# HGRN2 level score matmuls limited to the keys in use, and the conv-branch LayerNorm/SiLU tail re-split between ScalarE and VectorE

A Trainium2 kernel in raw Bass, reviewed for correctness before it was run.

## The reference

~~~python
import jax, jax.numpy as jnp
from jax import lax
import numpy as np
D_MODEL = 1024
BATCH = 1
SEQ = 512
DEPTH = 1
HGRN_HEADS = 8
HGRN_DK = 128
HGRN_DV = 128
HGRN_WIDTH = HGRN_HEADS * HGRN_DK
HGRN_CHUNK = 64
CONV_CH = D_MODEL // 2
CONV_WIDTH = 31
N_EXPERTS = 16
N_GROUPS = 4
EXPERTS_PER_GROUP = N_EXPERTS // N_GROUPS
TOP_K = 2
EXPERT_FF = 512
IN_COLS = 4 * HGRN_WIDTH + 2 * CONV_CH + 2 * D_MODEL
EPS = 1e-6
kernel_name = "hgrn2_conformer_gated_moe_adaln"
def _rmsnorm(x, g):
    xf = x.astype(jnp.float32)
    y = xf * lax.rsqrt(jnp.mean(xf * xf, axis=-1, keepdims=True) + EPS)
    return (y * g.astype(jnp.float32)).astype(x.dtype)
def _layernorm(x, g, b):
    xf = x.astype(jnp.float32)
    mu = jnp.mean(xf, axis=-1, keepdims=True)
    var = jnp.mean(jnp.square(xf - mu), axis=-1, keepdims=True)
    y = (xf - mu) * lax.rsqrt(var + EPS)
    return (y * g.astype(jnp.float32) + b.astype(jnp.float32)).astype(x.dtype)
def _modulate(h, shift, scale):
    return h * (1.0 + scale[:, None, :]) + shift[:, None, :]
def _hgrn2_chunkwise(q, k, v, log_f):
    B, S, H, DK = q.shape
    DV = v.shape[-1]
    N, C = S // HGRN_CHUNK, HGRN_CHUNK
    def to_chunks(t):
        return t.astype(jnp.float32).reshape(B, N, C, H, t.shape[-1]).transpose(1, 0, 3, 2, 4)
    qc, kc, vc = to_chunks(q), to_chunks(k), to_chunks(v)
    bc = jnp.cumsum(to_chunks(log_f), axis=-2)
    causal = jnp.tril(jnp.ones((C, C), dtype=bool))[:, :, None]
    def step(state, inp):
        q_, k_, v_, b_ = inp
        diff = b_[:, :, :, None, :] - b_[:, :, None, :, :]
        decay = jnp.where(causal, jnp.exp(jnp.where(causal, diff, 0.0)), 0.0)
        scores = jnp.einsum('bhtk,bhsk,bhtsk->bhts', q_, k_, decay)
        o_intra = jnp.einsum('bhts,bhsv->bhtv', scores, v_)
        o_inter = jnp.einsum('bhtk,bhkv->bhtv', q_ * jnp.exp(b_), state)
        b_last = b_[:, :, -1, :]
        k_dec = k_ * jnp.exp(b_last[:, :, None, :] - b_)
        new_state = jnp.exp(b_last)[..., None] * state + jnp.einsum('bhsk,bhsv->bhkv', k_dec, v_)
        return new_state, o_intra + o_inter
    state0 = jnp.zeros((B, H, DK, DV), jnp.float32)
    _, out = lax.scan(step, state0, (qc, kc, vc, bc))
    return out.transpose(1, 0, 3, 2, 4).reshape(B, S, H, DV).astype(v.dtype)
def _token_mixer(h, w_in, lb, onorm_g, w_o_hgrn, conv_w, conv_b, ln_g, ln_b, w_o_conv, w_out):
    B, S, _ = h.shape
    proj = h @ w_in
    cuts = [HGRN_WIDTH, 2 * HGRN_WIDTH, 3 * HGRN_WIDTH, 4 * HGRN_WIDTH,
            4 * HGRN_WIDTH + CONV_CH, 4 * HGRN_WIDTH + 2 * CONV_CH,
            4 * HGRN_WIDTH + 2 * CONV_CH + D_MODEL]
    q, fz, i, og, ca, cb, gate_a, gate_b = jnp.split(proj, cuts, axis=-1)
    f = lb + (1.0 - lb) * jax.nn.sigmoid(fz.astype(jnp.float32))
    log_f = jnp.log(f)
    k = (1.0 - f).astype(h.dtype)
    hs = (B, S, HGRN_HEADS, HGRN_DK)
    o = _hgrn2_chunkwise((q * (HGRN_DK ** -0.5)).reshape(hs), k.reshape(hs),
                         jax.nn.silu(i).reshape(B, S, HGRN_HEADS, HGRN_DV), log_f.reshape(hs))
    o = _rmsnorm(o, onorm_g).reshape(B, S, HGRN_HEADS * HGRN_DV) * jax.nn.silu(og)
    y_a = o @ w_o_hgrn
    u = ca * jax.nn.sigmoid(cb)
    kern = conv_w.astype(u.dtype).reshape(CONV_WIDTH, 1, CONV_CH)
    u = lax.conv_general_dilated(u, kern, window_strides=(1,), padding=[(CONV_WIDTH - 1, 0)],
                                 dimension_numbers=('NWC', 'WIO', 'NWC'),
                                 feature_group_count=CONV_CH) + conv_b
    u = jax.nn.silu(_layernorm(u, ln_g, ln_b))
    y_b = u @ w_o_conv
    merged = jax.nn.sigmoid(gate_a) * y_a + jax.nn.sigmoid(gate_b) * y_b
    return merged @ w_out
def _moe(h, w_router, router_bias, w_gate, w_up, w_down):
    B, S, D = h.shape
    T = B * S
    hf = h.reshape(T, D)
    scores = jax.nn.sigmoid((hf @ w_router).astype(jnp.float32))
    sel = scores + router_bias.astype(jnp.float32)
    grp = sel.reshape(T, N_GROUPS, EXPERTS_PER_GROUP)
    group_score = lax.top_k(grp, 2)[0].sum(-1)
    g_idx = jnp.argmax(group_score, axis=-1)
    in_grp = jnp.take_along_axis(grp, g_idx[:, None, None], axis=1)[:, 0]
    _, loc = lax.top_k(in_grp, TOP_K)
    e_idx = g_idx[:, None] * EXPERTS_PER_GROUP + loc
    w = jnp.take_along_axis(scores, e_idx, axis=1)
    w = w / jnp.sum(w, axis=-1, keepdims=True)
    comb = jnp.einsum('tk,tke->te', w, jax.nn.one_hot(e_idx, N_EXPERTS, dtype=jnp.float32)).astype(h.dtype)
    y = jnp.zeros_like(hf)
    for e in range(N_EXPERTS):
        a = jax.nn.silu(hf @ w_gate[e]) * (hf @ w_up[e])
        y = y + comb[:, e:e + 1] * (a @ w_down[e])
    return y.reshape(B, S, D)
def setup_inputs(seed: int = 0) -> dict:
    key = jax.random.key(seed)
    ks = jax.random.split(key, 24)
    f32 = jnp.float32
    def nrm(k, shape, scale):
        return jax.random.normal(k, shape, f32) * scale
    H_DV = HGRN_HEADS * HGRN_DV
    return {
        "x": nrm(ks[0], (BATCH, SEQ, D_MODEL), 1.0),
        "c": nrm(ks[1], (BATCH, D_MODEL), 1.0),
        "w_ada": nrm(ks[2], (DEPTH, D_MODEL, 6 * D_MODEL), 0.5 * D_MODEL ** -0.5),
        "b_ada": nrm(ks[3], (DEPTH, 6 * D_MODEL), 0.02),
        "norm_mix_g": 1.0 + nrm(ks[4], (DEPTH, D_MODEL), 0.02),
        "w_in": nrm(ks[5], (DEPTH, D_MODEL, IN_COLS), D_MODEL ** -0.5),
        "hgrn_lb_logits": nrm(ks[6], (DEPTH, HGRN_WIDTH), 0.5),
        "hgrn_onorm_g": 1.0 + nrm(ks[7], (DEPTH, HGRN_HEADS, HGRN_DV), 0.02),
        "w_o_hgrn": nrm(ks[8], (DEPTH, H_DV, D_MODEL), H_DV ** -0.5),
        "conv_w": nrm(ks[9], (DEPTH, CONV_WIDTH, CONV_CH), CONV_WIDTH ** -0.5),
        "conv_b": nrm(ks[10], (DEPTH, CONV_CH), 0.02),
        "conv_ln_g": 1.0 + nrm(ks[11], (DEPTH, CONV_CH), 0.02),
        "conv_ln_b": nrm(ks[12], (DEPTH, CONV_CH), 0.02),
        "w_o_conv": nrm(ks[13], (DEPTH, CONV_CH, D_MODEL), CONV_CH ** -0.5),
        "w_out": nrm(ks[14], (DEPTH, D_MODEL, D_MODEL), D_MODEL ** -0.5),
        "norm_ffn_g": 1.0 + nrm(ks[15], (DEPTH, D_MODEL), 0.02),
        "w_router": nrm(ks[16], (D_MODEL, N_EXPERTS), D_MODEL ** -0.5),
        "router_bias": nrm(ks[17], (N_EXPERTS,), 0.01),
        "w_gate_e": nrm(ks[18], (DEPTH, N_EXPERTS, D_MODEL, EXPERT_FF), D_MODEL ** -0.5),
        "w_up_e": nrm(ks[19], (DEPTH, N_EXPERTS, D_MODEL, EXPERT_FF), D_MODEL ** -0.5),
        "w_down_e": nrm(ks[20], (DEPTH, N_EXPERTS, EXPERT_FF, D_MODEL), EXPERT_FF ** -0.5),
        "final_norm_g": 1.0 + nrm(ks[21], (D_MODEL,), 0.02),
    }
def reference(x, c, w_ada, b_ada, norm_mix_g, w_in, hgrn_lb_logits, hgrn_onorm_g, w_o_hgrn,
              conv_w, conv_b, conv_ln_g, conv_ln_b, w_o_conv, w_out, norm_ffn_g,
              w_router, router_bias, w_gate_e, w_up_e, w_down_e, final_norm_g):
    p = jax.nn.softmax(hgrn_lb_logits.astype(jnp.float32), axis=0)
    lower_bounds = jnp.cumsum(p, axis=0) - p[0:1]
    c_act = jax.nn.silu(c)
    for l in range(DEPTH):
        mod = c_act @ w_ada[l] + b_ada[l]
        sh1, sc1, g1, sh2, sc2, g2 = jnp.split(mod, 6, axis=-1)
        h = _modulate(_rmsnorm(x, norm_mix_g[l]), sh1, sc1)
        x = x + g1[:, None, :] * _token_mixer(h, w_in[l], lower_bounds[l], hgrn_onorm_g[l], w_o_hgrn[l],
                                              conv_w[l], conv_b[l], conv_ln_g[l], conv_ln_b[l],
                                              w_o_conv[l], w_out[l])
        h = _modulate(_rmsnorm(x, norm_ffn_g[l]), sh2, sc2)
        x = x + g2[:, None, :] * _moe(h, w_router, router_bias, w_gate_e[l], w_up_e[l], w_down_e[l])
    return _rmsnorm(x, final_norm_g)
_drawn_inputs = setup_inputs
def setup_inputs(seed=0):
    import zlib
    import numpy as np
    out = dict(_drawn_inputs(seed))
    spreads = {}
    factors = {'norm_mix_g': 4.899,
     'hgrn_onorm_g': 22.958,
     'conv_b': 34.136,
     'conv_ln_g': 51.424,
     'conv_ln_b': 64.0,
     'final_norm_g': 7.608,
     'norm_ffn_g': 8.0,
     'router_bias': 8.0}
    for name, (base, spread) in spreads.items():
        noise = np.random.default_rng([zlib.crc32(name.encode()), seed]).standard_normal(out[name].shape)
        drawn = base * np.exp(spread * noise) if base else spread * noise
        out[name] = __import__('jax').numpy.asarray(drawn.astype(out[name].dtype))
    for name, factor in factors.items():
        out[name] = (out[name] * factor).astype(out[name].dtype)
    return out
~~~

## The kernel before

This version passed the check below.

Parts that the change does not touch are left out, as marked.

~~~python
from contextlib import ExitStack
import concourse.bass as bass
from concourse import mybir
import numpy as np
F32 = mybir.dt.float32
F32R = mybir.dt.float32r
I32 = mybir.dt.int32
ACT = mybir.ActivationFunctionType
ALU = mybir.AluOpType
AX = mybir.AxisListType
P = 128
T = 512
D = 1024
KT = D // P
TT = T // P
QH = 4
DK = 128
QSCALE = DK ** -0.5
CC = 512
CT = CC // P
CW = 31
PADW = CW - 1
NE = 16
FF = 512
EPS = 1e-6
CHW = 256
NUNIT = QH * TT
NLEV = 7
NJ = 24
NPAIR = 2 * T
PADIDX = 1 << 14
C_C, C_BADA, C_GMIX, C_LB, C_ON = 0, 8, 24, 32, 40
C_CW, C_CB, C_LG, C_LB2, C_WR = 48, 48 + CT * CW, 52 + CT * CW, 56 + CT * CW, 60 + CT * CW
C_ALL = C_WR + KT * NE
K_ID, K_ONE, K_MD, K_MC, K_MV, K_TRI, K_IO = 0, 128, 256, 384, 512, 640, 768
K_W4, K_VAL = K_IO + P, K_IO + P + 4
K_ALL = K_VAL + 2 * TT
ADA_DVE = (4, 1, 2, 3, 7)
# ... lines 39 to 51 left out
def trunk_kernel(nc, xT, x, cols, consts, masks, w_ada, b_ada_row, w_in, w_o_hgrn, w_o_conv,
# ... lines 53 to 65 left out
    with ctx:
# ... lines 67 to 75 left out
        for r, n in (("HT", 32768), ("WRAW", 16384), ("WS", 32768), ("F", 8192), ("K", 8192),
                     ("Q", 8192), ("V", 8192), ("TOT", 8192), ("OG", 8192), ("DG", 8192),
                     ("ST", 8192), ("UACC", 4 * CT * (T + PADW) + 8192), ("CS", 16384),
                     ("ON0", 16384), ("COLS", 4 * C_ALL), ("CONST", 4 * K_ALL),
                     ("MASK", 4 * NLEV * 64), ("TMP", 4096), ("RST", 2048), ("SMALL", 1024)):
# ... lines 81 to 86 left out
        f_t = at("f_t", "F", [P, QH, T])
        k_t = at("k_t", "K", [P, QH, T])
        q_t = at("q_t", "Q", [P, QH, T])
        v_t = at("v_t", "V", [P, TT, QH * DK])
# ... lines 91 to 99 left out
        for l in range(1, NLEV + 1):
            tot.append(at(f"tot{l}", "TOT", [P, 2048 >> l], F32, off[l]))
        u_t = at("u_t", "UACC", [P, CT, T + PADW])
        usq = at("usq", "UACC", [P, CT, T])
        acc = at("acc", "UACC", [P, CT, T], F32, 4 * CT * (T + PADW))
        cs_hi = at("cs_hi", "CS", [P, CT, T], F32R)
        cs_lo = at("cs_lo", "CS", [P, CT, T], F32R, 8192)
        xt_t = at("xt_t", "ON0", [P, KT, T])
        xsq = at("xsq", "CS", [P, KT, T])
        ada_c = at("ada_c", "UACC", [P, 8, CHW], F32, 4 * CT * (T + PADW))
        ada_w = [at(f"ada_w{i}", r, [P, KT, CHW]) for i, r in
                 enumerate(("F", "K", "Q", "V", "TOT", "OG", "DG", "ST"))]
# ... lines 112 to 122 left out
        gffn = at("gffn", "TMP", [P, D])
        cols_t = at("cols_t", "COLS", [P, C_ALL])
        con_t = at("con_t", "CONST", [P, K_ALL])
        mask_t = at("mask_t", "MASK", [P, NLEV * 64], I32)
# ... lines 127 to 165 left out
        proj = ctx.enter_context(nc.psum_tensor("proj", [P, 2, 512], F32))
        pp = ctx.enter_context(nc.psum_tensor("pp", [P, 1024], F32))
        ha = ctx.enter_context(nc.psum_tensor("ha", [P, 4, 512], F32))
# ... lines 169 to 174 left out
        sem = lambda name: ctx.enter_context(nc.semaphore(name))
# ... lines 176 to 222 left out
        s_l1 = sem("ln_pe")
        s_ld = sem("ln_dve")
        s_la = sem("ln_act")
        s_ch = sem("cs_hi_done")
        s_cl = sem("cs_lo_done")
# ... lines 228 to 300 left out
        SLOT = {}
# ... lines 302 to 311 left out
        O_NORM, O_SPLIT = {}, {}
# ... lines 313 to 318 left out
        POOL_SPLITS = [steps[at_step[z]][2] + 1 for z in (("q", 4), ("q", 6), ("gb", 4), ("gb", 6))]
# ... lines 320 to 322 left out
        for (s0, s1), n in taps.items():
            for q in range(s0, s1):
                total_taps += n
                conv_upto[q] = total_taps
        assert total_taps == CW * CT
        merged_steps = [at_step[("ya", i)] for i in range(8)]
        ADA_AT = [51, 53, 55] + [q for q in range(at_step[("ga", 0)], at_step[("ya", 7)] + 1) if q % 4 != 3]
# ... lines 330 to 356 left out
        NCH = len(chunks)
        @block.sync
        def _(sp):
            sp.dma_start(cols_t[:, :], cols).then_inc(s_par, 16)
            sp.dma_start(con_t[:, :], consts).then_inc(s_par, 16)
            sp.dma_start(xt_t[:, :, :], xT.rearrange("(k p) t -> p k t", p=P)).then_inc(s_xt, 16)
# ... lines 363 to 430 left out
        def _(pe):
            def mm3(outap, a_hi, a_lo, b_hi, b_lo, first, last):
                pe.matmul(outap, a_hi, b_hi, start=first, stop=False)
                pe.matmul(outap, a_hi, b_lo, start=False, stop=False)
                return pe.matmul(outap, a_lo, b_hi, start=False, stop=last)
            pe.wait_ge(s_par, 16 * 2)
            for k in range(KT):
                pe.wait_ge(s_xsq, k + 1)
                mm = pe.matmul(pp[:, 0:T], mean_d, xsq[:, k, :], start=(k == 0), stop=(k == KT - 1))
            mm.then_inc(s_p0, 1)
            pe.wait_ge(s_ca, 1)
            for pc in (0, 4, 5, 1, 6, 2, 3, 7):
                if pc not in ADA_DVE:
                    pe.wait_ge(s_ada[pc], 16)
                else:
                    pe.wait_ge(s_ac[pc], KT)
                for j in (2 * pc, 2 * pc + 1):
                    cs = slice(P * (j % 2), P * (j % 2) + P)
                    dst = ha[:, pc % 4, 2 * (pc // 4) + j % 2:2 * (pc // 4) + j % 2 + 1]
                    if pc not in ADA_DVE:
                        for k in range(KT):
                            mm = pe.matmul(dst, ada_w[pc][:, k, cs], cact[:, k:k + 1],
                                           start=(k == 0), stop=(k == KT - 1))
                    else:
                        mm = pe.matmul(dst, ada_c[:, pc, cs], ones[:, 0:1], start=True, stop=True)
                if pc in (4, 1, 2, 7):
                    mm.then_inc(s_p0, 1)
            def level(qd, l):
                if l == 0:
                    for h in range(QH):
                        evacuated(pe, at_step[("q", 4 * qd + h)])
                    pe.wait_ge(s_dg, 4 * qd + 4)
                    if qd == 0:
                        pe.wait_ge(s_sq0, 1)
                    for u in range(NUNIT):
                        mm = pe.matmul(pp[:, u:u + 1], dg_t[:, u // TT, P * (u % TT):P * (u % TT) + P],
                                       ones[:, 0:1], start=True, stop=True)
                    mm.then_inc(s_lvl, 1)
                    return
                m = 1 << (l - 1)
                pe.wait_ge(s_st, 8 * qd + l)
                if l > 1:
                    pe.wait_ge(s_qu, NLEV * qd + l - 1)
                    pe.wait_ge(s_ku, NLEV * qd + l - 1)
                else:
                    pe.wait_ge(s_k, 4 * qd + 4)
                for u in range(NUNIT):
                    h, c = u // TT, u % TT
                    mm = pe.matmul(pp[:, 64 * u:64 * u + 64], k_t[:, h, P * c:P * c + P],
                                   tblk(q_t[:, h, P * c:P * c + P], m, 1), start=True, stop=True)
                mm.then_inc(s_lvl, 1)
            def quad_part(what, qd):
                if what == "x1":
                    pe.wait_ge(s_ku, NLEV * (qd + 1))
                    pe.wait_ge(s_md, 12)
                    if qd:
                        pe.wait_ge(s_rt, 1)
                    for c in range(3):
                        for h in range(QH):
                            mm = pe.transpose(ha[:, c, P * h:P * h + P], k_t[:, h, P * c:P * c + P], ident)
                    mm.then_inc(s_x1, 1)
                elif what == "x2":
                    pe.wait_ge(s_kd, qd + 1)
                    for i in range(4):
                        evacuated(pe, at_step[("iv", 4 * qd + i)])
                    for c in range(3):
                        for h in range(QH):
                            mm = pe.matmul(ha[:, c, P * h:P * h + P], kd_t[:, QH * c + h, :],
                                           v_t[:, c, DK * h:DK * h + DK], start=True, stop=True)
                    mm.then_inc(s_x2, 1)
                elif what == "x3":
                    pe.wait_ge(s_ss, 5 * (qd + 1))
                    pe.wait_ge(s_st, 8 * (qd + 1))
                    pe.wait_ge(s_qu, NLEV * (qd + 1))
                    for h in range(QH):
                        for c in range(TT):
                            o = ha[:, h, P * c:P * c + P]
                            mm = pe.matmul(o, v_t[:, c, DK * h:DK * h + DK], st_t[:, TT * h + c, :],
                                           start=True, stop=(c == 0))
                            if c:
                                mm = pe.matmul(o, ss_t[:, c - 1, DK * h:DK * h + DK],
                                               q_t[:, h, P * c:P * c + P], start=False, stop=True)
                    mm.then_inc(s_x3, 1)
                else:
                    pe.wait_ge(s_oc, 2 * (qd + 1))
                    for h in range(QH):
                        mm = pe.matmul(ha[:, h, :], mean_v, osq[:, h, :], start=True, stop=True)
                    mm.then_inc(s_x4, 1)
            def layernorm_part(n):
                if n == 0:
                    pe.wait_ge(s_cv, CW * CT)
                    pe.wait_ge(s_st, 16)
                else:
                    pe.wait_ge(s_la, 1)
                for ct in range(CT):
                    mm = pe.matmul(pp[:, 512 * n:512 * n + 512], mean_c, (usq if n else acc)[:, ct, :],
                                   start=(ct == 0), stop=(ct == CT - 1))
                mm.then_inc(s_l1, 1)
            def rows_part(n):
# ... lines 530 to 538 left out
            for s, (kind, tile, n, t) in enumerate(steps):
# ... lines 540 to 554 left out
                else:
                    kk = CT if kind == "yb" else KT
                    for k in range(kk):
                        if s == 0:
# ... lines 559 to 591 left out
            def logits(tt):
                pe.wait_ge(s_h2c, tt + 1)
                for k in range(KT):
                    mm = pe.matmul(pp[0:NE, P * tt:P * tt + P], cols_t[:, C_WR + NE * k:C_WR + NE * k + NE],
                                   h2T[:, k, P * tt:P * tt + P], start=(k == 0), stop=(k == KT - 1))
                return mm
# ... lines 598 to 606 left out
            for tt in range(TT):
                mm = pe.transpose(pp[:, 512 + NE * tt:512 + NE * tt + NE], sc_T[:, P * tt:P * tt + P], ident[0:NE, 0:NE])
            mm.then_inc(s_sT, 1)
            pe.wait_ge(s_dv, 1)
            chosen = rt[:, 20, :]
            pe.matmul(pp[:, 576:640], tri, chosen, start=True, stop=False)
            for t2 in range(TT - 1):
                for tt in range(t2 + 1, TT):
                    pe.matmul(pp[:, 576 + NE * tt:576 + NE * tt + NE], ones, chosen[:, NE * t2:NE * t2 + NE],
                              start=False, stop=(t2 == TT - 2))
            pe.matmul(pp[:, 640:704], ones, chosen, start=True, stop=True).then_inc(s_rk, 1)
            for c in range(2 * TT):
                pe.wait_ge(s_oh1, c + 1)
                mm = pe.matmul(pp[:, 704:704 + NJ], slot1[:, c, :], job1[:, c, :], start=(c == 0), stop=(c == 2 * TT - 1))
            mm.then_inc(s_ix, 1)
            gate_ps, up_ps = proj[:, 0, :], proj[:, 1, :]
            def tokens(i, first=False):
# ... lines 624 to 628 left out
                for k in range(KT):
                    mm = pe.transpose(pp[:, P * k:P * k + P], xg[:, P * k:P * k + P], ident)
                mm.then_inc(s_xp, 1)
            def half(i, c, ps):
# ... lines 633 to 693 left out
        def _(act):
            act.wait_ge(s_par, 16 * 2)
            act.activation(cact[:, :], cols_t[:, C_C:C_C + 8], ACT.Sigmoid).then_inc(s_cs, 1)
            act.wait_ge(s_xt, 16)
            for k in range(KT):
                act.activation(xsq[:, k, :], xt_t[:, k, :], ACT.Square).then_inc(s_xsq, 1)
            act.wait_ge(s_eps, 1)
            act.wait_ge(s_p0, 1)
            act.activation(rst[:, :], pp[:, 0:T], ACT.Sqrt, bias=eps_c[:, 0:1]).then_inc(s_sq0, 1)
            def load_table(func, n):
                if n:
# ... lines 705 to 712 left out
            for k in range(KT):
                act.wait_ge(s_md, 3 * (k // 2) + 3)
                act.wait_ge(s_rdone, k // 4 + 1)
                act.activation(h_hi[:, k, :], xt_t[:, k, :], ACT.Identity, scale=mod1[:, 8 + k:9 + k],
                               bias=mod1[:, k:k + 1]).then_inc(s_hh, 1)
            def evacuate(s, kind, tile, n, t):
                bank = proj[:, s % 2, :]
                if kind == "cb":
                    tile_ready(act, s)
                    act.activation(acc[:, tile, :], bank, ACT.Sigmoid).then_inc(s_free[s % 2], 1)
                elif kind == "fz":
                    tile_ready(act, s)
                    if tile >= QH:
                        act.wait_ge(s_qu, 1)
                        act.wait_ge(s_ku, 1)
                        act.wait_ge(s_tot, 1)
                    act.activation(f_t[:, tile % QH, :], bank, ACT.Sigmoid).then_inc(s_free[s % 2], 1)
                elif kind in ("iv", "og"):
                    tile_ready(act, s)
                    before = [q for q in tmp_no if tmp_no[q] == tmp_no[s] - 2]
                    if before:
                        evacuated(act, before[0])
                    act.activation(tmp[:, tmp_no[s] % 2, :], bank, ACT.Sigmoid).then_inc(s_sig, 1)
                elif kind == "gb":
                    tile_ready(act, s)
# ... lines 738 to 741 left out
                    else:
                        act.wait_ge(s_x1, 2)
                    act.activation(mb_t[tile // 4][:, tile % 4, :], bank, ACT.Sigmoid).then_inc(s_free[s % 2], 1)
                elif kind == "ga":
                    tile_ready(act, s)
                    if tile < 2:
                        evacuated(act, [q for q in tmp_no if tmp_no[q] == tmp_no[s] - 2][0])
                    else:
                        act.wait_ge(s_ml, tile - 1)
                    act.activation(tmp[:, tmp_no[s] % 2, :], bank, ACT.Sigmoid).then_inc(s_free[s % 2], 1)
                elif kind == "ya":
                    act.wait_ge(s_mp, tile + 1)
# ... lines 754 to 761 left out
                    for j in range(2):
                        tt, q = 2 * t + j, 2 * tile + j
                        if q >= 8:
                            act.wait_ge(s_xs, q - 7)
                        act.activation(fsq[:, CHW * (q % 4):CHW * (q % 4) + CHW] if q % 8 < 4 else
                                       fsq2[:, CHW * (q % 4):CHW * (q % 4) + CHW],
                                       x2_t[:, tt, CHW * (tile // 2):CHW * (tile // 2) + CHW], ACT.Square,
                                       accum_out=nsq[:, tt, tile // 2:tile // 2 + 1]).then_inc(s_xs, 1)
            def o_split(qd, h):
                act.wait_ge(s_oo, QH * qd + h + 1)
                if qd:
                    act.wait_ge(s_x3, 2)
                act.activation(on_hi[qd][:, h, :], o_t[:, h, :], ACT.Copy).then_inc(s_oh, 1)
            def ada_load(g):
                wa = w_ada[0].rearrange("(k p) n -> p k n", p=P)
                if g >= 2:
                    act.wait_ge(s_aa, 8 * (g - 1))
                else:
                    act.wait_ge(s_ol, 2 * QH)
                for pc in range(2):
                    col = 2 * D + CHW * (2 * (g // 2) + pc)
                    kk = slice(4 * (g % 2), 4 * (g % 2) + 4)
                    act.dma_start(ada_p[pc][:, kk, :], wa[:, kk, col:col + CHW]).then_inc(s_ap[g % 2], 16)
            def item(what):
                if what[0] == "x1":
                    act.wait_ge(s_x1, what[1] + 1)
                    act.activation(kd_t[:, :, :].rearrange("p a b -> p (a b)"),
                                   ha[:, 0:3, :].rearrange("p a b -> p (a b)"), ACT.Copy).then_inc(s_kd, 1)
                elif what[0] == "x3":
                    act.wait_ge(s_x3, what[1] + 1)
                    act.activation(o_t[:, :, :], ha[:, :, :], ACT.Copy).then_inc(s_oc, 1)
                    act.activation(osq[:, :, :], ha[:, :, :], ACT.Square).then_inc(s_oc, 1)
                elif what[0] == "x4":
                    act.wait_ge(s_x4, what[1] + 1)
                    act.activation(osq[:, :, :], ha[:, :, :], ACT.Sqrt, bias=eps_c[:, 0:1]).then_inc(s_rt, 1)
                elif what == ("ln", 0):
                    act.wait_ge(s_ld, 1)
                    act.activation(usq[:, :, :], acc[:, :, :], ACT.Square).then_inc(s_la, 1)
                elif what == ("ln", 1):
                    act.wait_ge(s_l1, 2)
                    act.wait_ge(s_rdone, 2)
                    act.activation(rst[:, :], pp[:, 512:1024], ACT.Sqrt, bias=eps_c[:, 0:1]).then_inc(s_la, 1)
                    for ct in range(CT):
                        act.wait_ge(s_ld, 3 + ct)
                        act.activation(usq[:, ct, :], acc[:, ct, :], ACT.Identity,
                                       scale=cols_t[:, C_LG + ct:C_LG + ct + 1],
                                       bias=cols_t[:, C_LB2 + ct:C_LB2 + ct + 1]).then_inc(s_la, 1)
                        act.wait_ge(s_la, 3 + 2 * ct)
                        act.activation(acc[:, ct, :], usq[:, ct, :], ACT.Sigmoid).then_inc(s_la, 1)
                    for ct in range(CT):
                        act.wait_ge(s_cz, ct + 1)
                        if ct == 0:
                            act.wait_ge(s_p0, 1)
                        act.activation(cs_hi[:, ct, :], acc[:, ct, :], ACT.Copy).then_inc(s_ch, 1)
                elif what[0] == "row":
                    act.wait_ge(s_ar, what[1] + 1)
                    act.activation(rows[:, 2 * what[1]:2 * what[1] + 2, :].rearrange("p a (b n) -> p (a b) n", b=2),
                                   ha[:, :, :], ACT.Copy).then_inc(s_rw, 1)
            for s, (kind, tile, n, t) in enumerate(steps):
                if kind == "wo" and tile == 1:
                    load_table(ACT.Sqrt, 0)
                if t == 0 and n + 1 < NCH:
                    split_hi(n + 1)
                for qd, h in O_SPLIT.get(s, ()):
                    o_split(qd, h)
                evacuate(s, kind, tile, n, t)
                for what in SLOT.get(s, ()):
                    item(what)
                for g in range(16):
                    if s == (ADA_AT[g - 2] if g >= 2 else 48):
                        ada_load(g)
            act.wait_ge(s_nr, 1)
            act.activation(nst[:, 4:8], nst[:, 0:4], ACT.Sqrt, scale=1.0 / D, bias=eps_c[:, 0:1]).then_inc(s_xs, 1)
            load_table(ACT.Sigmoid, 1)
            def esplit(j, c, first=False):
                src = expert_raw(act, j, c)
                if not first:
                    act.wait_ge(s_eu[c], j)
                act.activation(e_hi[c][:, :], src[:, :], ACT.Copy).then_inc(s_hg if c < 4 else s_hd, 1)
            def h2T_copy(tt):
                act.wait_ge(s_h2p, tt + 1)
                act.activation(h2T[:, :, P * tt:P * tt + P],
                               ha[:, 2 * (tt % 2):2 * (tt % 2) + 2, :].rearrange("p a (k n) -> p (a k) n", n=P),
                               ACT.Copy).then_inc(s_h2c, 1)
            act.wait_ge(s_tile, len(steps))
            esplit(0, 0, True)
            h2T_copy(0)
            h2T_copy(1)
            esplit(0, 1, True)
            h2T_copy(2)
            h2T_copy(3)
            esplit(0, 2, True)
            act.wait_ge(s_lg, 1)
            act.activation(sc_T[:, :], pp[0:NE, 0:T], ACT.Sigmoid).then_inc(s_sc, 1)
            load_table(ACT.Silu, 2)
            esplit(0, 3, True)
# ... lines 858 to 864 left out
            def tokens_hi(i, first=False):
                act.wait_ge(s_xp, i + 1)
                if not first:
                    act.wait_ge(s_eu[3], i)
                act.activation(he_hi[:, :], pp[:, :], ACT.Copy).then_inc(s_heh, 1)
            def act_hi(i, first=False):
                act.wait_ge(s_ad, i + 1)
# ... lines 872 to 904 left out
        def _(dve):
            dve.memset(eps_c[:, :], EPS).then_inc(s_eps, 1)
            dve.memset(u_t[:, :, 0:PADW], 0.0).then_inc(s_pad, 1)
            dve.wait_ge(s_par, 16 * 2)
            dve.tensor_tensor(lbc[:, 0:8], cols_t[:, C_LB:C_LB + 8], cols_t[:, C_LB:C_LB + 8],
                              ALU.subtract).then_inc(s_lb, 1)
            dve.wait_ge(s_lb, 1)
# ... lines 912 to 916 left out
            dve.wait_ge(s_cs, 1)
            dve.tensor_tensor(cact[:, :], cact[:, :], cols_t[:, C_C:C_C + 8], ALU.mult).then_inc(s_ca, 1)
            def ada_first(*pieces):
                for k in range(KT):
# ... lines 921 to 941 left out
            def mod_columns(i):
                dve.wait_ge(s_p0, i + 2)
                for n, q in enumerate((2 * i, 8 + 2 * i)):
                    dve.tensor_tensor(mod1[:, q:q + 2], ha[:, i, 2 * n:2 * n + 2], cols_t[:, C_BADA + q:C_BADA + q + 2],
                                      ALU.add).then_inc(s_md, 1)
                dve.wait_ge(s_md, 3 * i + 2)
                dve.scalar_tensor_tensor(mod1[:, 8 + 2 * i:10 + 2 * i], mod1[:, 8 + 2 * i:10 + 2 * i], 1.0,
                                         cols_t[:, C_GMIX + 2 * i:C_GMIX + 2 * i + 2],
                                         ALU.add, ALU.mult).then_inc(s_md, 1)
            def h_low(k):
# ... lines 952 to 966 left out
            def evacuate(s, kind, tile, n, t):
# ... lines 968 to 970 left out
                if kind == "ca":
                    evacuated(dve, at_step[("cb", tile)])
                    tile_ready(dve, s)
                    if tile == 0:
                        dve.wait_ge(s_pad, 1)
                    dve.tensor_tensor(u_t[:, tile, PADW:], bank, acc[:, tile, :], ALU.mult).then_inc(free, 1)
                elif kind == "fz":
                    evacuated(dve, s)
                    dve.tensor_scalar(f_t[:, h, :], f_t[:, h, :], lbc[:, 8 + tile:9 + tile],
                                      lbc[:, tile:tile + 1], ALU.mult, ALU.add).then_inc(s_fd, 1)
                elif kind == "q":
                    tile_ready(dve, s)
                    dve.wait_ge(s_k, tile + 1)
                    if qd:
                        dve.wait_ge(s_x3, 1)
                    dve.scalar_tensor_tensor(dg_t[:, h, :], bank, QSCALE, k_t[:, h, :],
                                             ALU.mult, ALU.mult).then_inc(s_dg, 1)
                    dve.scalar_tensor_tensor(q_t[:, h, :], bank, QSCALE, f_t[:, h, :],
# ... lines 989 to 1048 left out
            def conv(upto):
                while conv_at[0] < min(upto, CW * CT):
                    i = conv_at[0]
                    w, ct = i // CT, i % CT
                    src = u_t[:, ct, w:w + T]
                    tap = cols_t[:, C_CW + CW * ct + w:C_CW + CW * ct + w + 1]
                    if w == 0:
                        evacuated(dve, at_step[("ca", ct)])
                        dve.tensor_scalar(acc[:, ct, :], src, tap, cols_t[:, C_CB + ct:C_CB + ct + 1],
                                          ALU.mult, ALU.add).then_inc(s_cv, 1)
                    else:
                        dve.wait_ge(s_cv, i - CT + 1)
                        dve.scalar_tensor_tensor(acc[:, ct, :], src, tap, acc[:, ct, :],
                                                 ALU.mult, ALU.add).then_inc(s_cv, 1)
                    conv_at[0] += 1
            def item(what):
                if what[0] == "lev" and what[2] == 0:
# ... lines 1066 to 1069 left out
                    dve.tensor_tensor(st_t[:, :, :], ident.rearrange("p (o n) -> p o n", o=1).broadcast_to([P, NUNIT, P]),
                                      pp[:, 0:NUNIT].rearrange("p (u o) -> p u o", o=1).broadcast_to([P, NUNIT, P]),
                                      ALU.mult).then_inc(s_st, 1)
                elif what[0] == "lev":
                    qd, l = what[1], what[2]
                    m = 1 << (l - 1)
                    dve.wait_ge(s_lvl, 8 * qd + l + 1)
                    dve.wait_ge(s_st, 8 * qd + l)
                    dst = st_t[:, :, :].rearrange("p u (b two m) -> p u b two m", two=2, m=m)[:, :, :, 1, :]
                    if l == 1 and qd == 0:
                        dve.wait_ge(s_par2, 16)
                    msk = mask_t[:, 64 * (l - 1):64 * l].rearrange("p (o b m) -> p o b m", o=1, m=m)
                    dve.copy_predicated(dst, msk.broadcast_to([P, NUNIT, 64 // m, m]),
                                        pp[:, :].rearrange("p (u b m) -> p u b m", u=NUNIT, m=m)).then_inc(s_st, 1)
                    if l == 1:
                        dve.wait_ge(s_fd, 4 * qd + 4)
                    else:
                        dve.wait_ge(s_tot, NLEV * qd + l - 1)
                        dve.wait_ge(s_qu, NLEV * qd + l - 1)
                    qv = tblk(q_t[:, :, :].rearrange("p h t -> p (h t)"), m, 1)
                    tv = flat(tot[l - 1]).rearrange("p (b two) -> p b two", two=2)[:, :, 0:1]
                    dve.tensor_tensor(qv, qv, tv.broadcast_to([P, 1024 // m, m]), ALU.mult).then_inc(s_qu, 1)
                elif what[0] == "x2":
                    qd = what[1]
                    dve.wait_ge(s_x2, qd + 1)
                    dve.tensor_copy(ss_t[:, 0, :], ha[:, 0, :]).then_inc(s_ss, 1)
                    for c in (1, 2):
                        dec = tot[NLEV][:, :].rearrange("p (h c) -> p h c", c=TT)[:, :, c:c + 1]
                        dve.wait_ge(s_ss, 5 * qd + 2 * c - 1)
                        dve.tensor_tensor(ss_t[:, c, :].rearrange("p (h n) -> p h n", h=QH),
                                          ss_t[:, c - 1, :].rearrange("p (h n) -> p h n", h=QH),
                                          dec.broadcast_to([P, QH, DK]), ALU.mult).then_inc(s_ss, 1)
                        dve.wait_ge(s_ss, 5 * qd + 2 * c)
                        dve.tensor_tensor(ss_t[:, c, :], ss_t[:, c, :], ha[:, c, :], ALU.add).then_inc(s_ss, 1)
                elif what == ("ln", 0):
                    dve.wait_ge(s_l1, 1)
                    dve.tensor_tensor(acc[:, :, :], acc[:, :, :],
                                      pp[:, 0:T].rearrange("p (o t) -> p o t", o=1).broadcast_to([P, CT, T]),
                                      ALU.subtract).then_inc(s_ld, 1)
                elif what == ("ln", 1):
                    dve.wait_ge(s_la, 2)
                    dve.reciprocal(rst[:, :], rst[:, :]).then_inc(s_ld, 1)
                    dve.wait_ge(s_ld, 2)
                    for ct in range(CT):
                        dve.tensor_tensor(acc[:, ct, :], acc[:, ct, :], rst[:, :], ALU.mult).then_inc(s_ld, 1)
                    for ct in range(CT):
                        dve.wait_ge(s_la, 4 + 2 * ct)
                        dve.tensor_tensor(acc[:, ct, :], acc[:, ct, :], usq[:, ct, :], ALU.mult).then_inc(s_cz, 1)
                    for ct in range(CT):
                        dve.wait_ge(s_ch, ct + 1)
                        dve.tensor_tensor(cs_lo[:, ct, :], acc[:, ct, :], cs_hi[:, ct, :].bitcast(F32),
                                          ALU.subtract).then_inc(s_cl, 1)
            def o_norm(qd, h):
                dve.wait_ge(s_rt, qd + 1)
                dve.reciprocal(osq[:, h, :], osq[:, h, :]).then_inc(s_or, 1)
                dve.wait_ge(s_or, 2 * QH * qd + 2 * h + 1)
                g = cols_t[:, C_ON + 4 * qd + h:C_ON + 4 * qd + h + 1]
                dve.scalar_tensor_tensor(o_t[:, h, :], o_t[:, h, :], g, osq[:, h, :],
                                         ALU.mult, ALU.mult).then_inc(s_or, 1)
            def o_lo(qd, h):
                dve.wait_ge(s_oh, QH * qd + h + 1)
                dve.tensor_tensor(on_lo[qd][:, h, :], o_t[:, h, :], on_hi[qd][:, h, :].bitcast(F32),
                                  ALU.subtract).then_inc(s_ol, 1)
            def ada_half(g):
                for k in range(4):
                    for pc in range(2):
                        col = CHW * (2 * (g // 2) + pc)
                        dst = ada_acc[:, col // D, col % D:col % D + CHW]
                        if k == 0:
                            dve.wait_ge(s_ap[g % 2], 32 * (g // 2 + 1))
                            if g == 0:
                                dve.wait_ge(s_ab, 16)
                        if g % 2 or k:
                            dve.wait_ge(s_aa, 8 * g + 2 * k - 1 + pc)
                        kk = 4 * (g % 2) + k
                        dve.scalar_tensor_tensor(dst, ada_p[pc][:, kk, :], cact[:, kk:kk + 1], dst,
                                                 ALU.mult, ALU.add).then_inc(s_aa, 1)
            def merged_lo(tile):
                dve.wait_ge(s_mh, tile + 1)
                sl = tmp[:, tmp_no[at_step[("ga", tile)]] % 2, :]
                dve.tensor_tensor(m_lo[:, tile, :], sl, m_hi[:, tile, :].bitcast(F32), ALU.subtract).then_inc(s_ml, 1)
            for s, (kind, tile, n, t) in enumerate(steps):
                if t == 0 and n + 1 < NCH and n + 1 not in POOL_SPLITS:
                    split_lo(n + 1)
                for g, at_ in enumerate(ADA_AT):
                    if at_ == s:
                        ada_half(g)
                if s - 1 in merged_steps[:-1]:
                    merged_lo(steps[s - 1][1])
                evacuate(s, kind, tile, n, t)
                for qd, h in O_NORM.get(s, ()):
# ... lines 1161 to 1203 left out
            dve.wait_ge(s_sT, 1)
            scores = pp[:, 512:512 + TT * NE]
            tt_(by_tt(r(1)), by_tt(scores), rb_t[:, :].rearrange("p (o e) -> p o e", o=1).broadcast_to([P, TT, NE]), ALU.add)
            go(dve.tensor_copy(r(0), scores))
# ... lines 1208 to 1266 left out
            cnt, nb, incl, start = [r(17, 16 * a, 16 * a + 16) for a in range(4)]
            go(dve.tensor_reduce(cnt, pp[:, 640:704].rearrange("p (a e) -> p e a", a=TT), AX.X, ALU.add))
            go(dve.tensor_copy(rank, pp[:, 576:640]))
            settle()
            go(dve.tensor_scalar(nb, cnt, float(P), 1.0, ALU.is_gt, ALU.add))
# ... lines 1272 to 1308 left out
            dve.wait_ge(s_ix, 1)
            go(dve.tensor_scalar(r(27, 0, NJ), pp[:, 704:704 + NJ], 0.0, float(PADIDX + 1), ALU.is_equal, ALU.mult))
            settle()
            go(dve.scalar_tensor_tensor(idx_s[:, :], pp[:, 704:704 + NJ], -1.0, r(27, 0, NJ), ALU.add, ALU.add))
            settle()
            dve.tensor_single_scalar(idx_g[:, :], idx_s[:, :], T - 1, ALU.bitwise_and).then_inc(s_ig, 1)
            dve.memset(nst[:, 0:1], 0.0).then_inc(s_y, 1)
            elo(0, 3)
            def tokens_lo(i):
                dve.wait_ge(s_heh, i + 1)
                dve.tensor_tensor(he_lo[:, :], pp[:, :], he_hi[:, :].bitcast(F32), ALU.subtract).then_inc(s_hel, 1)
            def product(i, first=False):
                dve.wait_ge(s_sg, i + 1)
# ... lines 1322 to 1374 left out
        def _(pool):
# ... lines 1376 to 1404 left out
            for s, (kind, tile, n, t) in enumerate(steps):
                if t == 0 and n + 1 in POOL_SPLITS:
                    split_lo(n + 1)
                if kind == "fz":
                    pool.wait_ge(s_fd, tile + 1)
                    if tile >= QH:
                        pool.wait_ge(s_x1, 1)
                    pool.tensor_scalar(k_t[:, tile % QH, :], f_t[:, tile % QH, :], -1.0, 1.0,
                                       ALU.mult, ALU.add).then_inc(s_k, 1)
                    if tile % QH == QH - 1:
                        totals(tile // QH)
                for what in SLOT.get(s, ()):
                    if what[0] == "lev" and what[2] > 0:
# ... lines 1418 to 1423 left out
                        else:
                            pool.wait_ge(s_k, 4 * qd + 4)
                        kv = tblk(k_t[:, :, :].rearrange("p h t -> p (h t)"), m, 0)
                        tv = flat(tot[l - 1]).rearrange("p (b two) -> p b two", two=2)[:, :, 1:2]
                        pool.tensor_tensor(kv, kv, tv.broadcast_to([P, 1024 // m, m]), ALU.mult).then_inc(s_ku, 1)
# ... lines 1429 to 1432 left out
                if (1, QH - 1) in O_NORM.get(s, ()):
                    pool.wait_ge(s_cl, CT)
                    pool.memset(ada_acc[:, :, :], 0.0).then_inc(s_az, 1)
            def gather(i, first=False):
# ... lines 1437 to 1479 left out
def kernel(**inputs):
# ... lines 1481 to 1485 left out
    cols = np.concatenate([
        per_channel(a["c"]), per_channel(a["b_ada"][0, :2 * D]), per_channel(a["norm_mix_g"]),
        per_channel(a["hgrn_lb_logits"][0]), per_channel(a["hgrn_onorm_g"]),
        a["conv_w"][0].T.reshape(CT, P, CW).transpose(1, 0, 2).reshape(P, CT * CW),
        per_channel(a["conv_b"]), per_channel(a["conv_ln_g"]), per_channel(a["conv_ln_b"]),
        a["w_router"].reshape(KT, P, NE).transpose(1, 0, 2).reshape(P, KT * NE)], axis=1)
    one = np.ones((P, P), np.float32)
    consts = np.concatenate([np.eye(P, dtype=np.float32), one, one / D, one / CC, one / DK,
                             np.triu(one, 1), np.tile(np.arange(P, dtype=np.float32), (P, 1)),
                             np.tile(np.array([4, 3, 2, 1], np.float32), (P, 1)),
# ... lines 1496 to 1514 left out
    for name, v in feed.items():
        v = np.ascontiguousarray(v)
        arrays[f"in_{name}"] = v
        args.append(nc.dram_tensor(f"in_{name}", v.shape, mybir.dt.from_np(v.dtype), kind="ExternalInput").ap())
    args.append(nc.dram_tensor("h2_rows", (T, D), F32, kind="Internal").ap())
    args.append(nc.dram_tensor("y_rows", (NPAIR, D), F32, kind="Internal").ap())
    args.append(nc.dram_tensor("out_0", (T, D), F32, kind="ExternalOutput").ap())
# ... lines 1522 to 1525 left out
~~~

## The change

At the upper levels of the chunk recursion, only keys in the first half of a block can match queries in the second half, so the last `m` key rows are never selected. The score matmul therefore drops those columns of the stationary operand when `m >= 16`. In the conv LayerNorm, ScalarE now applies scale, bias and Sigmoid in one activation. VectorE computes the same affine value in place and multiplies the two, which shortens the chain between the engines by one ScalarE pass per tile.

~~~diff
--- before.py
+++ after.py
@@ -473,11 +473,12 @@
                     pe.wait_ge(s_qu, NLEV * qd + l - 1)
                     pe.wait_ge(s_ku, NLEV * qd + l - 1)
                 else:
                     pe.wait_ge(s_k, 4 * qd + 4)
+                keys = P - m if m >= 16 else P
                 for u in range(NUNIT):
                     h, c = u // TT, u % TT
-                    mm = pe.matmul(pp[:, 64 * u:64 * u + 64], k_t[:, h, P * c:P * c + P],
+                    mm = pe.matmul(pp[0:keys, 64 * u:64 * u + 64], k_t[:, h, P * c:P * c + keys],
                                    tblk(q_t[:, h, P * c:P * c + P], m, 1), start=True, stop=True)
                 mm.then_inc(s_lvl, 1)
             def quad_part(what, qd):
                 if what == "x1":
@@ -802,13 +803,11 @@
                     act.wait_ge(s_rdone, 2)
                     act.activation(rst[:, :], pp[:, 512:1024], ACT.Sqrt, bias=eps_c[:, 0:1]).then_inc(s_la, 1)
                     for ct in range(CT):
                         act.wait_ge(s_ld, 3 + ct)
-                        act.activation(usq[:, ct, :], acc[:, ct, :], ACT.Identity,
+                        act.activation(usq[:, ct, :], acc[:, ct, :], ACT.Sigmoid,
                                        scale=cols_t[:, C_LG + ct:C_LG + ct + 1],
                                        bias=cols_t[:, C_LB2 + ct:C_LB2 + ct + 1]).then_inc(s_la, 1)
-                        act.wait_ge(s_la, 3 + 2 * ct)
-                        act.activation(acc[:, ct, :], usq[:, ct, :], ACT.Sigmoid).then_inc(s_la, 1)
                     for ct in range(CT):
                         act.wait_ge(s_cz, ct + 1)
                         if ct == 0:
                             act.wait_ge(s_p0, 1)
@@ -1112,9 +1111,13 @@
                     dve.wait_ge(s_ld, 2)
                     for ct in range(CT):
                         dve.tensor_tensor(acc[:, ct, :], acc[:, ct, :], rst[:, :], ALU.mult).then_inc(s_ld, 1)
                     for ct in range(CT):
-                        dve.wait_ge(s_la, 4 + 2 * ct)
+                        dve.wait_ge(s_la, 3 + ct)
+                        dve.tensor_scalar(acc[:, ct, :], acc[:, ct, :], cols_t[:, C_LG + ct:C_LG + ct + 1],
+                                          cols_t[:, C_LB2 + ct:C_LB2 + ct + 1], ALU.mult, ALU.add).then_inc(s_ld, 1)
+                    for ct in range(CT):
+                        dve.wait_ge(s_ld, 7 + ct)
                         dve.tensor_tensor(acc[:, ct, :], acc[:, ct, :], usq[:, ct, :], ALU.mult).then_inc(s_cz, 1)
                     for ct in range(CT):
                         dve.wait_ge(s_ch, ct + 1)
                         dve.tensor_tensor(cs_lo[:, ct, :], acc[:, ct, :], cs_hi[:, ct, :].bitcast(F32),
~~~

## The check

The check is the build for the chip, then a run in the instruction-level simulator with its race detector on. The run must end, and the outputs must be finite and agree with the reference within bounds. The ways it can end:

A. it passes
B. a data race: two accesses to the same memory (SBUF, PSUM or DRAM) that nothing orders, a PSUM bank conflict among them
C. a semaphore race: a wait that different increments can meet, or an increment or clear that is not ordered with a wait and can change what the wait sees
D. deadlock or hang: instructions wait on each other for ever, whether the build finds the cycle, the simulator stops, or the run times out
E. NaN or inf turns up in an output or on the way
F. wrong values: finite, but they differ from the reference by more than the check allows
G. a read of memory that was never written or still holds another tile's data, or an access out of bounds
H. the build refuses the kernel: no space, an operand or instruction that the hardware rules do not allow, or a check of the builder such as low-precision accumulation
I. the chip stops the program with an error

## The review, before the run

**Key rows.** `m = 1 << (l - 1)`, so levels 1–4 keep 128 rows. Levels 5, 6 and 7 write 112, 96 and 64 rows of `pp`. `copy_predicated` still reads `pp[:, :]` over all 128 partitions, which raises two questions.

- Are the dropped rows ever selected? The PSUM partition is the key, since the stationary operand is `k_t`. Queries come from `tblk(..., m, 1)`, the second halves. A valid key for block b lies in [2mb, 2mb+m), and the last block is b = 64/m − 1, so the largest key is 127 − m. Rows from 128 − m up must have mask zero. A nonzero mask there would overwrite a pair settled at a lower level, or admit a non-causal one, and the earlier version would have been wrong.
- Are the unwritten rows NaN? No. Level 4 writes all 128 rows of all 1024 columns in each quad, before level 5. Rows 112–127 hold finite old scores that the mask rejects.

**PSUM bits.** Each score matmul is `start=True, stop=True`, so nothing accumulates. The PSUM page of the Trainium skill says that a starting matmul clears bits, not data. The old code already read columns whose bits a later start in the same bank had cleared. Outputs start at partition 0, and `k_t[:, h, P * c:P * c + keys]` matches `pp[0:keys, ...]`.

**PSUM ordering.** PE waits `s_st >= 8*qd + l` before level l, and DVE waits `s_lvl >= 8*qd + l + 1` before reading. The old rows come from an earlier PE instruction covered by the same count. LayerNorm reuses `pp` only after `s_st >= 16`.

**`s_la` counts.** `("ln", 0)` gives 1 and Sqrt gives 2. The four Sigmoids now give 3, 4, 5 and 6. DVE's `s_la, 3 + ct` names exactly the Sigmoid of tile ct. PE's `s_la, 1` and DVE's `s_la, 2` are unaffected. The removed self-wait `3 + 2 * ct` guarded a ScalarE read that no longer exists.

**`s_ld` counts.** The mean subtraction gives 1, the reciprocal 2, the four products 3–6, and the new `tensor_scalar` ops 7–10. ScalarE's `3 + ct` still names the products, because all four are issued on DVE before the first new increment. DVE's `7 + ct` names its own affine result before it is read. All increments come from one in-order engine.

**`acc`.** ScalarE reads `acc[ct]` after `s_ld >= 3 + ct`. DVE overwrites it only after `s_la >= 3 + ct`, when that read has finished. The same wait implies that the earlier DVE product has landed, so the in-place read is safe. The final product increments `s_cz`, which gates the `cs_hi` copy.

**`usq`.** ScalarE overwrites it after `s_l1 >= 2`, when PE has finished with the squares. DVE reads it after `s_la >= 3 + ct`. The visible aliasing guard `s_cl` comes later than that read.

**Deadlock.** DVE issues all products, then waits for the Sigmoids, which need only those products. ScalarE then waits on `s_cz`, which needs only the Sigmoids and DVE's own work. There is no cycle.

**Operands and numerics.** `tensor_scalar` with two fp32 `[P, 1]` columns has the form already used for conv tap 0. Activation with pointer scale and bias was already used with Identity. VectorE and ScalarE may round the affine differently by an ulp, which is harmless.

**Least trusted place.** The final value of `s_la` falls from 10 to 6. A wait in an omitted section for more than 6 would hang. Every visible wait agrees with the new count, and downstream consumers are gated by `s_cz`, `s_ch` and `s_cl`, whose counts are unchanged.

Chances: A 0.88, B 0.03, C 0.01, D 0.03, E 0.01, F 0.02, G 0.01, H 0.01, I 0.00.

Forecast: A

## The result

The version passed the check.

## An earlier try

An earlier version of this change read memory that it had not written, or went out of bounds:

~~~text
RuntimeError: Attempt to read data for psum tensor pp (id: 2) accessed memory that's partially uninitialized
~~~

From that version to this one:

~~~diff
--- before.py
+++ after.py
@@ -468,19 +468,19 @@
                     mm.then_inc(s_lvl, 1)
                     return
                 m = 1 << (l - 1)
                 pe.wait_ge(s_st, 8 * qd + l)
                 if l > 1:
                     pe.wait_ge(s_qu, NLEV * qd + l - 1)
                     pe.wait_ge(s_ku, NLEV * qd + l - 1)
                 else:
                     pe.wait_ge(s_k, 4 * qd + 4)
-                keys = P - m
+                keys = P - m if m >= 16 else P
                 for u in range(NUNIT):
                     h, c = u // TT, u % TT
                     mm = pe.matmul(pp[0:keys, 64 * u:64 * u + 64], k_t[:, h, P * c:P * c + keys],
                                    tblk(q_t[:, h, P * c:P * c + P], m, 1), start=True, stop=True)
                 mm.then_inc(s_lvl, 1)
             def quad_part(what, qd):
                 if what == "x1":
                     pe.wait_ge(s_ku, NLEV * (qd + 1))
                     pe.wait_ge(s_md, 12)
~~~

## Which parts matter

Each of these was run through the same check:

- the change without its part at lines 477 to 479 (from `for u in range(NUNIT):`) of the kernel before: passed the check
- the change without its part at lines 806 to 810 (from `act.activation(usq[:, ct, :], acc[:, ct, :], ACT.Identity,`) of the kernel before: failed with a data race ("RaceCondition: Single-core race (core 0) / WRITE(acc_74) without proper synchronization with prior op WRITE(acc_74) which is DVE instruction #316, but this WRITE is only synchronized with DVE instructions through #312. / Prior Instruction I-5160 : DVE TensorScalarPtr wait:S[ln_act]>=3 out=[dt.float32@acc_74_set:[[2048, 128], [1, 512]]] in=[dt.float32@acc_74_set:[[2048, 128], [1, 512]], dt.float32@cols_t_104_set+176:[[312, 128], [1, 1]], dt.float32@cols_t_104_set+180:[[312, 128], [1, 1]]] op0=AluOpType.mult reverse0=False op1=AluOpType.add reverse1=False ")
- the change without its part at lines 1116 to 1116 (from `dve.wait_ge(s_la, 4 + 2 * ct)`) of the kernel before: deadlocked ("DeadlockException: Deadlock detected! / simulate(): machine quiescent with 54 timeline(s) still parked — deadlock: /   core 0 I-226: parked on SemWait { wait: SyncWait { sync_type: semaphore, id: 114, ant_name: Some("chunk_lo_done"), wait_mode: sem_ge_imm, wait_value: Some(24), wait_reg: None }, receive_overhead_ns: 0 }")

## Why

The change has two independent parts. With the reduced-key matmuls left out, the check still passed, so the LayerNorm part stands without them.

**Rows of `pp` not written at the upper levels.** `keys = P - m if m >= 16 else P` gives 128 rows at levels 1–4, then 112, 96 and 64. VectorE still reads every row through `pp[:, :]` in `copy_predicated`. The condition keeps those reads initialised. The level-4 matmuls write all 128 rows of all 1024 columns, 16 units of 64. What level 5 leaves alone in rows 112–127 is therefore level 4's finite scores. Levels 6 and 7 leave rows from levels 4–6.

The earlier try dropped that condition and failed with "accessed memory that's partially uninitialized" on `pp`. With `keys = P - m`, level 1 writes 127 rows. Among the printed lines, earlier writers of `pp` are the mean matmul into `pp[:, 0:T]` and level 0 into columns 0–15. On those lines, row 127 of columns 512–1023 had no writer before the first level-1 read. The message does not print the failing read, so that placement comes from the code. A mask that rejects a row does not excuse reading it.

**The rejected rows do not reach the scores.** The last block's valid keys end at 2m(64/m − 1) + m − 1 = 127 − m, so rows from 128 − m up are never wanted. The mask contents are among the omitted lines. The passing comparison with the reference agrees with this.

**`acc` between ScalarE and VectorE.** ScalarE reads `acc[:, ct, :]` after `act.wait_ge(s_ld, 3 + ct)` and in that loop now writes `usq` and no longer `acc`. VectorE rewrites `acc` in place after `dve.wait_ge(s_la, 3 + ct)`, when that read is done.

The run that kept the old ScalarE pair shows the need for the matching half. There the Identity raised `s_la` to 3, which released VectorE's affine on tile 0. The old `act.activation(acc[:, ct, :], usq[:, ct, :], ACT.Sigmoid)` then wrote the same tile. The report names the VectorE op waiting on `ln_act` >= 3 as the prior write, #316, against a write synchronised only through #312. If #312 is the tile-0 product (`s_ld` = 3), three more products follow and the first affine is #316. The second writer is not printed; the old Sigmoid fits.

**The count of `s_la`.** One Square, one Sqrt and four Sigmoids make 6, where the old pair made 10. In the run with the old VectorE loop, ScalarE issues all four Sigmoids before its `s_cz` waits. VectorE's `4 + 2 * ct` is met at 4 and 6, then asks for 8 at `ct` = 2. No later printed instruction raises `s_la` further, and ScalarE itself then stops at `s_cz` >= 3. The check reported a deadlock. The parked wait it prints, `chunk_lo_done` at 24, appears to be downstream.

**VectorE after itself.** The affine results raise `s_ld` to 7–10, and `dve.wait_ge(s_ld, 7 + ct)` precedes each product that reads them. The VectorE page of the Trainium skill says that the pipeline drain does not make a same-engine read after write safe, so a wait is the documented guard. The same page also reports that one intervening VectorE operation removed the stale read it measured, and here three stand between each affine and its product, so nothing shown says that silicon would go wrong without this wait. A version without it was not run.

**Not settled.** A lower threshold such as `m >= 2` would also cover every row by the printed lines; it was not run. Nor does any run time the change.

## On a chip

By the PSUM page of the Trainium skill, a matmul writing fewer partitions than a whole quadrant leaves the other partitions' data untouched, and every score matmul here overwrites with `start=True`, so the kept rows should behave on trn2 as they did in the simulator. Nothing shown measures on silicon the small difference between the affine inside ScalarE's Sigmoid and the one VectorE computes.

## The review in hindsight

The forecast of a pass was right. Two steps decided it. "Level 4 writes all 128 rows of all 1024 columns in each quad, before level 5" rules out the kind of read on which the earlier try failed, one of rows that no matmul had yet written. The `s_la` recount to 6, with DVE's wait at `3 + ct`, closes the one that deadlocked when the old VectorE loop was kept.

The `acc` paragraph also rested on the right point: ScalarE only reads that tile now, and the read has finished before VectorE overwrites it. The run with the old ScalarE pair raced on precisely that tile.

The place given least trust was a possible wait above 6 on `s_la` in the omitted lines. That was a fair choice, since a stale count does hang the kernel. No real flaw stands out.

## What to carry to other kernels

When a producer is narrowed but its consumer still reads the full tile under a mask, find the earlier full-width write that covers every byte still read, starting at the first trip; the simulator refuses the read even where the mask discards the value. When an operation moves from one engine to another, recount every increment of the semaphores on both sides, and change the waits and the buffer's writers together. Here each LayerNorm half without the other either raced or hung.
